# SiLU of the mixer's q, k, v and of the normalised long-conv channels moved from a Tanh plus a Vector multiply to one Silu activation on the Scalar engine

A Trainium2 kernel in raw Bass, reviewed for correctness before it was run.

## The reference

~~~python
import math
import jax, jax.numpy as jnp
from jax import lax
import numpy as np
D_MODEL = 1024
BATCH = 1
SEQ = 512
DEPTH = 2
CHUNK = 64
N_HEADS_DN = 8
HEAD_DIM_DN = 128
KEY_WIDTH = N_HEADS_DN * HEAD_DIM_DN
SHORT_CONV = 4
CONV_CH = D_MODEL
DW_WIDTH = 31
D_FF = 2816
IN_COLS = 4 * KEY_WIDTH + 2 * N_HEADS_DN + 2 * CONV_CH + 2 * D_MODEL
EPS = 1e-6
kernel_name = 'hybrid_gdn_conformer_macaron_trunk'
def rmsnorm(x, w):
    xf = x.astype(jnp.float32)
    y = xf * lax.rsqrt(jnp.mean(xf * xf, axis=-1, keepdims=True) + EPS)
    return (y * w.astype(jnp.float32)).astype(x.dtype)
def l2norm(x):
    xf = x.astype(jnp.float32)
    return xf * lax.rsqrt(jnp.sum(xf * xf, axis=-1, keepdims=True) + EPS)
def swiglu(x, w_gate, w_up, w_down):
    return (jax.nn.silu(x @ w_gate) * (x @ w_up)) @ w_down
def causal_depthwise_conv(x, w):
    width = w.shape[0]
    return lax.conv_general_dilated(
        x, w[:, None, :].astype(x.dtype), window_strides=(1,),
        padding=[(width - 1, 0)], dimension_numbers=('NWC', 'WIO', 'NWC'),
        feature_group_count=x.shape[-1])
def gated_delta_chunked(q, k, v, g, beta):
    bsz, seq, heads, dk = q.shape
    dv = v.shape[-1]
    n_chunks = seq // CHUNK
    def to_chunks(t):
        return t.reshape(bsz, n_chunks, CHUNK, heads, -1).transpose(0, 3, 1, 2, 4)
    q, k, v = to_chunks(q), to_chunks(k), to_chunks(v)
    g = g.reshape(bsz, n_chunks, CHUNK, heads).transpose(0, 3, 1, 2)
    beta = beta.reshape(bsz, n_chunks, CHUNK, heads).transpose(0, 3, 1, 2)
    gc = jnp.cumsum(g, axis=-1)
    idx = jnp.arange(CHUNK)
    strict = idx[:, None] > idx[None, :]
    incl = idx[:, None] >= idx[None, :]
    diff = gc[..., :, None] - gc[..., None, :]
    decay_strict = jnp.exp(jnp.where(strict, diff, -jnp.inf))
    decay_incl = jnp.exp(jnp.where(incl, diff, -jnp.inf))
    kb = k * beta[..., None]
    m = jnp.einsum('bhnid,bhnjd->bhnij', kb, k) * decay_strict
    eye = jnp.eye(CHUNK, dtype=m.dtype)
    rhs = jnp.concatenate([v * beta[..., None], kb * jnp.exp(gc)[..., None]], axis=-1)
    sol = lax.linalg.triangular_solve(eye + m, rhs, left_side=True, lower=True)
    u, w = sol[..., :dv], sol[..., dv:]
    attn = jnp.einsum('bhnid,bhnjd->bhnij', q, k) * decay_incl
    g_last = gc[..., -1]
    qd = q * jnp.exp(gc)[..., None]
    kd = k * jnp.exp(g_last[..., None] - gc)[..., None]
    xs = tuple(jnp.moveaxis(t, 2, 0) for t in (u, w, qd, kd, attn, jnp.exp(g_last)))
    def step(state, inp):
        u_c, w_c, qd_c, kd_c, a_c, eg = inp
        v_new = u_c - jnp.einsum('bhck,bhkv->bhcv', w_c, state)
        o = jnp.einsum('bhck,bhkv->bhcv', qd_c, state) + jnp.einsum('bhij,bhjv->bhiv', a_c, v_new)
        state = state * eg[..., None, None] + jnp.einsum('bhck,bhcv->bhkv', kd_c, v_new)
        return state, o
    s0 = jnp.zeros((bsz, heads, dk, dv), jnp.float32)
    _, o = lax.scan(step, s0, xs)
    return o.transpose(1, 0, 3, 2, 4).reshape(bsz, seq, heads, dv)
def hybrid_mixer(h, w_in, qkv_conv_w, a_log, dt_bias, head_norm, w_a_out,
                 dw_conv_w, dw_conv_b, conv_norm, w_b_out, w_o):
    bsz, seq, _ = h.shape
    proj = h @ w_in
    bounds = np.cumsum([3 * KEY_WIDTH, KEY_WIDTH, N_HEADS_DN, N_HEADS_DN, 2 * CONV_CH]).tolist()
    qkv, g_out, a, b, glu, gates = jnp.split(proj, bounds, axis=-1)
    qkv = jax.nn.silu(causal_depthwise_conv(qkv, qkv_conv_w))
    q, k, v = jnp.split(qkv, 3, axis=-1)
    shp = (bsz, seq, N_HEADS_DN, HEAD_DIM_DN)
    q = l2norm(q.reshape(shp)) * (HEAD_DIM_DN ** -0.5)
    k = l2norm(k.reshape(shp))
    v = v.reshape(shp).astype(jnp.float32)
    beta = jax.nn.sigmoid(b.astype(jnp.float32))
    g = -jnp.exp(a_log.astype(jnp.float32)) * jax.nn.softplus(
        a.astype(jnp.float32) + dt_bias.astype(jnp.float32))
    o = gated_delta_chunked(q, k, v, g, beta)
    o = rmsnorm(o, head_norm) * jax.nn.silu(g_out.reshape(shp).astype(jnp.float32))
    y_a = o.reshape(bsz, seq, KEY_WIDTH).astype(h.dtype) @ w_a_out
    val, gt = jnp.split(glu, 2, axis=-1)
    c = val * jax.nn.sigmoid(gt)
    c = causal_depthwise_conv(c, dw_conv_w) + dw_conv_b
    c = jax.nn.silu(rmsnorm(c, conv_norm))
    y_b = c @ w_b_out
    gate_a, gate_b = jnp.split(gates, 2, axis=-1)
    merged = jax.nn.sigmoid(gate_a) * y_a + jax.nn.sigmoid(gate_b) * y_b
    return merged @ w_o
def setup_inputs(seed: int = 0) -> dict:
    key = jax.random.key(seed)
    ks = jax.random.split(key, 24)
    def nrm(k, shape, scale):
        return jax.random.normal(k, shape, jnp.float32) * scale
    def gain(k, shape):
        return 1.0 + 0.02 * jax.random.normal(k, shape, jnp.float32)
    dt = jnp.exp(jax.random.uniform(ks[9], (DEPTH, N_HEADS_DN), jnp.float32,
                                    minval=float(np.log(1e-3)), maxval=float(np.log(1e-1))))
    return {
        'x': nrm(ks[0], (BATCH, SEQ, D_MODEL), 1.0),
        'ffn1_norm': gain(ks[1], (DEPTH, D_MODEL)),
        'ffn1_w_gate': nrm(ks[2], (DEPTH, D_MODEL, D_FF), D_MODEL ** -0.5),
        'ffn1_w_up': nrm(ks[3], (DEPTH, D_MODEL, D_FF), D_MODEL ** -0.5),
        'ffn1_w_down': nrm(ks[4], (DEPTH, D_FF, D_MODEL), D_FF ** -0.5),
        'mix_norm': gain(ks[5], (DEPTH, D_MODEL)),
        'w_in': nrm(ks[6], (DEPTH, D_MODEL, IN_COLS), D_MODEL ** -0.5),
        'qkv_conv_w': nrm(ks[7], (DEPTH, SHORT_CONV, 3 * KEY_WIDTH), SHORT_CONV ** -0.5),
        'a_log': jnp.log(jax.random.uniform(ks[8], (DEPTH, N_HEADS_DN), jnp.float32,
                                            minval=1.0, maxval=16.0)),
        'dt_bias': dt + jnp.log(-jnp.expm1(-dt)),
        'head_norm': gain(ks[10], (DEPTH, HEAD_DIM_DN)),
        'w_a_out': nrm(ks[11], (DEPTH, KEY_WIDTH, D_MODEL), KEY_WIDTH ** -0.5),
        'dw_conv_w': nrm(ks[12], (DEPTH, DW_WIDTH, CONV_CH), DW_WIDTH ** -0.5),
        'dw_conv_b': nrm(ks[13], (DEPTH, CONV_CH), 0.02),
        'conv_norm': gain(ks[14], (DEPTH, CONV_CH)),
        'w_b_out': nrm(ks[15], (DEPTH, CONV_CH, D_MODEL), CONV_CH ** -0.5),
        'w_o': nrm(ks[16], (DEPTH, D_MODEL, D_MODEL), D_MODEL ** -0.5),
        'ffn2_norm': gain(ks[17], (DEPTH, D_MODEL)),
        'ffn2_w_gate': nrm(ks[18], (DEPTH, D_MODEL, D_FF), D_MODEL ** -0.5),
        'ffn2_w_up': nrm(ks[19], (DEPTH, D_MODEL, D_FF), D_MODEL ** -0.5),
        'ffn2_w_down': nrm(ks[20], (DEPTH, D_FF, D_MODEL), D_FF ** -0.5),
        'final_norm': gain(ks[21], (D_MODEL,)),
    }
def reference(x, ffn1_norm, ffn1_w_gate, ffn1_w_up, ffn1_w_down, mix_norm, w_in,
              qkv_conv_w, a_log, dt_bias, head_norm, w_a_out, dw_conv_w, dw_conv_b,
              conv_norm, w_b_out, w_o, ffn2_norm, ffn2_w_gate, ffn2_w_up, ffn2_w_down,
              final_norm):
    for l in range(DEPTH):
        x = x + 0.5 * swiglu(rmsnorm(x, ffn1_norm[l]), ffn1_w_gate[l], ffn1_w_up[l], ffn1_w_down[l])
        x = x + hybrid_mixer(rmsnorm(x, mix_norm[l]), w_in[l], qkv_conv_w[l], a_log[l], dt_bias[l],
                             head_norm[l], w_a_out[l], dw_conv_w[l], dw_conv_b[l], conv_norm[l],
                             w_b_out[l], w_o[l])
        x = x + 0.5 * swiglu(rmsnorm(x, ffn2_norm[l]), ffn2_w_gate[l], ffn2_w_up[l], ffn2_w_down[l])
    return rmsnorm(x, final_norm)
_drawn_inputs = setup_inputs
def setup_inputs(seed=0):
    import zlib
    import numpy as np
    out = dict(_drawn_inputs(seed))
    spreads = {}
    factors = {'ffn1_norm': 4.189,
     'mix_norm': 3.152,
     'head_norm': 24.451,
     'dw_conv_b': 11.435,
     'conv_norm': 36.358,
     'ffn2_norm': 15.62,
     'final_norm': 20.375}
    for name, (base, spread) in spreads.items():
        noise = np.random.default_rng([zlib.crc32(name.encode()), seed]).standard_normal(out[name].shape)
        drawn = base * np.exp(spread * noise) if base else spread * noise
        out[name] = __import__('jax').numpy.asarray(drawn.astype(out[name].dtype))
    for name, factor in factors.items():
        out[name] = (out[name] * factor).astype(out[name].dtype)
    return out
~~~

## The kernel before

This version passed the check below.

Parts that the change does not touch are left out, as marked.

~~~python
from contextlib import ExitStack
import numpy as np
import concourse.bass as bass
from concourse import mybir
from concourse.alu_op_type import AluOpType as ALU
P = 128
DEPTH, SEQ, D, FF, HEADS = 2, 512, 1024, 2816, 8
KT = D // P
FT = FF // P
NC = SEQ // P
TAPS, SC = 31, 4
CONV = TAPS + 1
EPS = 1e-6
SLOTS = 4
UNIT = KT * P
DSPLIT = [(0, 8), (8, 16), (16, 22)]
F32, F32R = mybir.dt.float32, mybir.dt.float32r
ACT = mybir.ActivationFunctionType
R_F1, R_D1, R_H, R_T, R_O, R_F2, R_D2, R_LAYER = 0, 11, 17, 29, 37, 39, 50, 56
V_F1, V_D1, V_H, V_T, V_O, V_F2, V_D2, V_LAYER = 0, 11, 17, 18, 24, 26, 37, 43
G_LAYER = 13
PRE = 3
T_Q, T_K, T_V, T_G, T_VAL, T_GT, T_GA, T_GB = (KT * i for i in range(8))
C_AB, N_AB = 4 * D, 16
PR_DW, PR_B, PR_CN, PR_F1, PR_MIX, PR_F2, PR_QKV, PR_FIN, PR_N = 0, 31, 32, 33, 34, 35, 36, 48, 49
HALF = SEQ // 2
I_ID, I_INCL, I_CAP, I_UP, I_LV = 0, 1, 2, 3, 4
LEVELS, BASE = 6, 2
SIDE = 2 << BASE
GROUPS = P // SIDE
QUAD = 32
N_CONST = I_LV + LEVELS - BASE
AB_V, AB_G = 15, 13
HS_G, HS_GC, HS_NEG, HS_BETA, HS_KD, HS_GL, HS_N = 0, 1, 2, 3, 4, 5, 6
# ... lines 35 to 53 left out
PE_ORDER = "H H gr kt H kk kq H so H H H vt H H H rows H H H H H H fb H H H H H".split()
for _l in range(BASE, LEVELS):
    PE_ORDER += ("H H H " if BASE < _l < LEVELS - 1 else "H H H H " if _l == LEVELS - 1 else "").split() + f"xt{_l} y{_l} H H H xy{_l}".split()
PE_ORDER += "H H H xtf H H H vn0 H H os0".split()
for _c in range(1, NC):
    PE_ORDER += f"H H p{_c} H H vn{_c} H H H os{_c}".split()
HALVES = 12
LATE = 10
assert PE_ORDER.count("H") == 6 * HALVES, PE_ORDER.count("H")
PE_STEPS = [x for x in PE_ORDER if x not in ("H", "so", "fb")]
PE_TAIL = ["so", "fb"]
DVE_STEPS = ["hs", "kT", "qT", "dmin", "skE", "rden", "bnk2", "neg", "NT", "vT", "diag", "cin", "own"]
DVE_STEPS += [f"z{SIDE - 1}"] + [f"z{_k}{_x}" for _k in range(SIDE - 2, 0, -1) for _x in "pa"] + ["X0", f"yd{BASE}", "attnT"]
DVE_STEPS += [f"yd{_l}" for _l in range(BASE + 1, LEVELS)]
DVE_STEPS += ["vn0", "s0"]
for _c in range(1, NC):
    DVE_STEPS += [f"r{_c}", f"vn{_c}"] + ([f"s{_c}"] if _c < NC - 1 else [])
DVE_TAIL = ["og", "vE", "oF", "olo"]
ACT_STEPS = ["thk", "thq", "thv", "ksq", "eg", "decT", "kd", "near"]
ACT_STEPS += ["n2", "n3", "n4", "n5", "sgc"]
for _l in range(BASE, LEVELS):
    ACT_STEPS += [f"XO{_l}", f"XE{_l}", f"XT{_l}"]
ACT_STEPS += ["XF", "vs", "XTF", "qsq"]
POOL_STEPS = ["qd", "rk"]
ACT_DENSE = ["q_raw", "q_tap", "k_raw", "k_tap", "v_raw", "v_tap", "g_th", "val", "gt_th"]
DVE_DENSE = ["dcol", "q1", "q2", "q3", "k1", "k2", "k3", "v1", "v2", "v3"]
def trunk(nc, x, params_in, ffn1_w_gate, ffn1_w_up, ffn1_w_down, w_in, w_ab, a_log, dt_bias, head_norm, w_a_out, w_b_out, w_o,
          ffn2_w_gate, ffn2_w_up, ffn2_w_down, consts, out):
    ds = bass.ds
    with ExitStack() as ctx:
# ... lines 84 to 103 left out
        vs = sb("vs", [SEQ])
        ssq = sb("ssq", [SEQ])
        sqb = [sb(f"sqb{i}", [SEQ]) for i in range(2)]
        hf = [sb(f"hf{i}", [SEQ]) for i in range(2)]
        hb = [*hf, *sqb]
        YD = sb("YD", [2 * P])
        pcol = sb("pcol", [KT, PR_N])
        nrm = sb("nrm", [4, NC])
        pw = sb("pw", [2, NC])
        hnw = sb("hnw", [1])
        hnh = sb("hnh", [1])
        ncol = sb("ncol", [PR_FIN])
        next_phase()
        arena = place[0]
        x_sq = sb("x_sq", [KT, SEQ])
        place[0] = arena
        act_hi = sb("act_hi", [FT, SEQ], F32R)
        act_lo = sb("act_lo", [FT, SEQ], F32R)
        sg_f, a_f = hf, sqb
# ... lines 123 to 146 left out
        S, R, VN = (sb(n, [P]) for n in ("S", "R", "VN"))
# ... lines 148 to 181 left out
        bank = [ctx.enter_context(nc.psum_tensor(f"bank{i}", [P, SEQ], F32)) for i in range(8)]
        def sem(name):
            return ctx.enter_context(nc.semaphore(name))
# ... lines 185 to 224 left out
        ablo_done = sem("ablo_done")
        ab_pe = sem("ab_pe")
        ab_v = sem("ab_v")
        ab_a = sem("ab_a")
        taps = sem("taps")
        csq_done = sem("csq_done")
        cf_done = sem("cf_done")
        cth_done = sem("cth_done")
        cn_done = sem("cn_done")
        cp_done = sem("cp_done")
        ab_h = sem("ab_h")
        hn_done = sem("hn_done")
        chi_done = sem("chi_done")
        clo_v = sem("clo_v")
        gate_done = sem("gate_done")
        t_done = sem("t_done")
        th_done = sem("th_done")
        ta_done = sem("ta_done")
        mg_done = sem("mg_done")
# ... lines 244 to 268 left out
        X_TILES = 8 + 24 * DEPTH
# ... lines 270 to 277 left out
        NO = {2: (Y, 0), 3: (Y, 1), 4: (thv, 0), 5: (thv, 1)}
# ... lines 279 to 366 left out
        def _(pe):
# ... lines 368 to 482 left out
            for l in range(DEPTH):
# ... lines 484 to 528 left out
                def each(o, a, b, name):
                    for c in range(NC):
                        m = mm(o[:, c * P:c * P + P], a[:, c * P:c * P + P], b[:, c * P:c * P + P])
                    m.then_inc(*pe_dn.step(name))
                def turn(o, a, name):
                    for c in range(NC):
                        m = nc.tensor.transpose(o[:, c * P:c * P + P], a[:, c * P:c * P + P], ident)
                    m.then_inc(*pe_dn.step(name))
                def stage(name, rn):
                    def ve(n, r=rn):
                        pe.wait_ge(ve_dn.sem, ve_dn.after(r, n))
                    def ac(n, r=rn):
                        pe.wait_ge(ac_dn.sem, ac_dn.after(r, n))
                    if name == "gr":
                        ve("hs")
                        for c in range(NC):
                            m = mm(bank[0][:, c * P:c * P + P], whole(hs[:, HS_GC, c:c + 1]), ident, start=(c == 0), stop=(c == NC - 1), is_transpose=True)
                        m.then_inc(*pe_dn.step(name))
                    elif name == "kt":
                        ve("kT")
                        turn(bank[1], kT, name)
                    elif name == "kk":
                        each(bank[2], kT, kT, name)
                    elif name == "kq":
                        ve("qT")
                        each(bank[3], kT, qT, name)
                    elif name == "vt":
                        ve("vT")
                        pe.wait_ge(ve_tl.sem, ve_tl.after(rn - 1, "og"))
                        turn(bank[4], va, name)
                    elif name == "rows":
                        ve("own")
                        mm(bank[2][:, 0:SIDE * wide], cst[:, I_LV, :], own.rearrange("p r f -> p (r f)")).then_inc(*pe_dn.step(name))
                    elif name[0] == "y":
                        lv = int(name[1:])
                        ac(f"n{lv}")
                        ac(f"XE{lv}")
                        t, at = NO[lv]
                        for q in range(2):
                            m = mm(bank[1][:, q * P:q * P + P], t[:, (at * 2 + q) * P:(at * 2 + q + 1) * P], X[:, (2 + q) * P:(3 + q) * P])
                        m.then_inc(*pe_dn.step(name))
                    elif name[:2] == "xy":
                        pass
# ... lines 572 to 575 left out
                    elif name[:2] == "xt":
                        ac(f"XO{name[2:]}")
                        for q in range(2):
                            m = nc.tensor.transpose(bank[2][:, q * P:q * P + P], X[:, q * P:q * P + P], ident)
                        m.then_inc(*pe_dn.step(name))
                    elif name[:2] == "vn":
                        c = int(name[2:])
# ... lines 583 to 585 left out
                        else:
                            ac("XTF")
                        mm(bank[1][:, 0:P], XT[:, c * P:c * P + P], (R[:, :] if c else vs[:, 0:P])).then_inc(*pe_dn.step(name))
                    elif name[:2] == "os":
                        c = int(name[2:])
# ... lines 591 to 697 left out
                N = KT - PRE
# ... lines 699 to 721 left out
        def _(act):
# ... lines 723 to 795 left out
            def hi_half(c, h):
                t = slice(h * (UNIT // 2), (h + 1) * (UNIT // 2))
                act.wait_ge(half_in if c + h == 0 else raw_landed[c], 16)
                act.wait_ge(used, c + 1)
                nc.scalar.activation(w_hi[c][:, t], raw[c][:, t], ACT.Copy).then_inc((half_hi, hi_done)[h], 1)
            act.wait_ge(init, 3)
            nc.scalar.activation(nrm[:, 2:4, :], pw[:, :, :], ACT.Copy, scale=pw[:, 1, 0:1])
# ... lines 803 to 815 left out
            for l in range(DEPTH):
                ffn(l, 0, R_F1, R_D1, 0, 8)
                act.wait_ge(wab_in, l * 64 + 64)
                nc.scalar.activation(wab_hi[:, :, :], wab_raw[:, :, :], ACT.Copy).then_inc(abhi_done, 1)
                def ab_first():
                    act.wait_ge(ab_v, l * AB_V + 4)
                    nc.scalar.activation(abw[:, 1, :, :], abw[:, 1, :, :], ACT.Exp, scale=-1.0).then_inc(ab_a, 1)
                    nc.scalar.activation(abw[:, 5, :, :].rearrange("p h c -> p c h"), ab[:, :, 8:16], ACT.Tanh, scale=0.5).then_inc(ab_a, 1)
                def ab_exps():
                    act.wait_ge(ab_v, l * AB_V + AB_G + 1)
                    act.wait_ge(ab_pe, l * 3 + 3)
                    nc.scalar.activation(abw[:, 2, :, :], hsc[:, :, HS_GC, :], ACT.Exp).then_inc(ab_a, 1)
                    nc.scalar.activation(hsc[:, :, HS_KD, :], abw[:, 0, :, :], ACT.Exp).then_inc(ab_a, 1)
                    nc.scalar.activation(hsc[:, :, HS_GL, :], abw[:, 3, :, :], ACT.Exp).then_inc(ab_a, 1)
                def dense_steps(t, Rd, c0, rd):
                    if rd == l * 8:
                        act.wait_ge(scaled, l * 6 + t + 1)
                    else:
                        act.wait_ge(used, Rd * 4 + (c0 + t + 1 + SLOTS))
                    if rd == l * 8 and t == 3:
                        act.wait_ge(hlo_g, l * 4 + 4)
                        act.wait_ge(hlo_v, l * 4 + 4)
                    bk = bank[6 + t % 2]
                    if rd is None:
                        if t == 0:
                            act.wait_ge(ve_dn.sem, ve_dn.after(l * 8 + 7, "vT"))
                            act.wait_ge(pe_dn.sem, pe_dn.after(l * 8 + 7, "vt"))
                        m = t // 2 + PRE * (t % 2)
                        nc.scalar.activation(mg[:, m, :], bk[:, :], ACT.Tanh, scale=0.5).then_inc(gate_done, 1)
                    elif t < 3:
                        n, dst, acc = (("q", q_raw, qa), ("k", k_raw, ka), ("v", v_raw, va))[t]
                        act.wait_ge(ve_ds.sem, ve_ds.after(rd - 1, f"{n}3"))
                        nc.scalar.activation(dst[:, SC - 1:], bk[:, :], ACT.Copy).then_inc(*ac_ds.step(f"{n}_raw"))
                        act.wait_ge(ve_dn.sem, ve_dn.after(rd - 1, f"{n}T"))
                        if n == "v":
                            act.wait_ge(pe_dn.sem, pe_dn.after(rd - 1, "vt"))
                        act.wait_ge(ve_ds.sem, ve_ds.after(rd, "dcol"))
                        w = PR_QKV + 3 * (SC - 1) + t
                        nc.scalar.activation(acc[:, :], bk[:, :], ACT.Copy, scale=dcol[:, w:w + 1]).then_inc(*ac_ds.step(f"{n}_tap"))
                    elif t == 3:
                        act.wait_ge(ve_cr.sem, ve_cr.after(rd - 1, "craw"))
                        nc.scalar.activation(gth[:, :], bk[:, :], ACT.Tanh, scale=0.5).then_inc(*ac_ds.step("g_th"))
                    elif t == 4:
                        act.wait_ge(ve_cr.sem, ve_cr.after(rd - 1, "craw"))
                        nc.scalar.activation(valb[:, :], bk[:, :], ACT.Copy).then_inc(*ac_ds.step("val"))
                    else:
                        act.wait_ge(ve_sg.sem, ve_sg.after(rd, "sg"))
                        nc.scalar.activation(gth[:, :], bk[:, :], ACT.Tanh, scale=0.5).then_inc(*ac_ds.step("gt_th"))
                def c_square(m, last=False):
                    act.wait_ge(taps, l * (8 * CONV) + (m + 2) * CONV)
                    if m >= 3:
                        act.wait_ge(csq_done, l * 7 + (m - 2))
                    dst = csum if m == 0 else csq[m % 2]
                    nc.scalar.activation(dst[:, :], c_all[:, m, :], ACT.Square).then_inc(cf_done, 1)
                def first_head(dense):
                    Rd, c0, rd = dense
# ... lines 872 to 875 left out
                    norm_hi(l, range(4, KT - 1))
                    nc.scalar.activation(alb[:, 0, :], alb[:, 0, :], ACT.Exp).then_inc(ab_a, 1)
                    hi(Rd, c0 + 5, residue=True)
                    norm_hi(l, range(KT - 1, KT))
# ... lines 880 to 884 left out
                    silu_halves(rd)
                    negative(c0 + 7)
                    dense_steps(4, *dense)
                    hi(Rd, c0 + 8)
                    ab_exps()
                    negative(c0 + 8)
                    front(rd)
                    dense_steps(5, *dense)
                def silu_halves(rd):
                    act.wait_ge(pe_dn.sem, pe_dn.after(rd - 1, "xtf"))
                    act.wait_ge(ve_ds.sem, ve_ds.after(rd, "k3"))
                    nc.scalar.activation(Y[:, :], ka[:, :], ACT.Tanh).then_inc(*ac_dn.step("thk"))
                    nc.scalar.activation(X[:, :], qa[:, :], ACT.Tanh).then_inc(*ac_dn.step("thq"))
                def front(rn):
                    act.wait_ge(ve_ds.sem, ve_ds.after(rn, "v3"))
                    nc.scalar.activation(thv[:, :], va[:, :], ACT.Tanh).then_inc(*ac_dn.step("thv"))
                def o_round(rn):
                    act.wait_ge(ve_tl.sem, ve_tl.after(rn, "oF"))
                    nc.scalar.activation(o_hi[:, rn % HEADS, :], og[:, :], ACT.Copy).then_inc(*ac_tl.step("ohi"))
                def head(dense, rn, held, before=True):
                    Rd, c0, rd = dense
                    gates = rd is None
                    def ve(n, r=rn):
                        act.wait_ge(ve_dn.sem, ve_dn.after(r, n))
                    def pe_(n, r=rn):
                        act.wait_ge(pe_dn.sem, pe_dn.after(r, n))
                    def halves(lv):
                        if lv > BASE:
                            pe_(f"xy{lv - 1}")
                        else:
                            ve("X0")
                        nc.scalar.activation(packed(X, 0, lv), alternate(bank[0], lv, 1), ACT.Copy).then_inc(*ac_dn.step(f"XO{lv}"))
                        nc.scalar.activation(packed(X, 1, lv), alternate(bank[0], lv, 0), ACT.Copy).then_inc(*ac_dn.step(f"XE{lv}"))
                    def turned(lv):
                        pe_(f"xt{lv}")
                        nc.scalar.activation(XT[:, 0:2 * P], bank[2][:, 0:2 * P], ACT.Copy).then_inc(*ac_dn.step(f"XT{lv}"))
                    def odd_columns(lv):
                        nc.scalar.activation(packed(*NO[lv], lv), alternate(NT, lv, 1), ACT.Copy).then_inc(*ac_dn.step(f"n{lv}"))
                    def first_tap(j):
                        if j == 0:
                            act.wait_ge(ve_cr.sem, ve_cr.after(rn, "craw"))
                            nc.scalar.activation(cacc[0][:, :], c_raw[:, 0:SEQ], ACT.Identity, bias=ncol[:, PR_B:PR_B + 1], scale=ncol[:, 0:1]).then_inc(taps, 1)
                        else:
                            nc.scalar.activation(cacc[1][:, :], c_raw[:, 1:1 + SEQ], ACT.Copy, scale=ncol[:, 1:2]).then_inc(taps, 1)
                    def squares(*ms):
                        if gates:
                            for m in ms:
                                c_square(m)
                    pe_("kt")
                    for c in range(NC):
                        a = nc.scalar.activation(vs[:, c * P:c * P + P], bank[1][:, c * P:c * P + P], ACT.Square, accum_out=ksum[:, c:c + 1])
                    a.then_inc(*ac_dn.step("ksq"))
                    ve("dmin")
                    nc.scalar.activation(qd[:, :], bank[0][:, :], ACT.Exp).then_inc(*ac_dn.step("eg"))
                    nc.scalar.activation(dec[:, :], dec[:, :], ACT.Exp).then_inc(*ac_dn.step("decT"))
                    for c in range(NC):
                        a = nc.scalar.activation(kd[:, c * P:c * P + P], bank[1][:, c * P:c * P + P], ACT.Copy, scale=hs[:, HS_KD, c:c + 1])
                    a.then_inc(*ac_dn.step("kd"))
                    ve("NT")
                    for q in range(P // QUAD):
                        w = slice(q * QUAD, q * QUAD + QUAD)
                        a = nc.scalar.activation(near[w], chunked(NT)[w, :, w], ACT.Copy)
                    a.then_inc(*ac_dn.step("near"))
                    odd_columns(2)
                    odd_columns(3)
                    hi(*held)
                    ve("vT")
                    odd_columns(4)
                    odd_columns(5)
                    negative(held[1])
                    act.wait_ge(ve_tl.sem, ve_tl.after(rn - 1, "og"))
                    act.wait_ge(ve_sg.sem, ve_sg.after(rn, "sg"))
                    nc.scalar.activation(sgc[:, :], sgn[:, :], ACT.Copy).then_inc(*ac_dn.step("sgc"))
                    dense_steps(0, *dense)
                    hi(Rd, c0 + 4)
                    halves(2)
# ... lines 961 to 976 left out
                    pe_(f"xy{LEVELS - 1}")
                    nc.scalar.activation(X[:, :], bank[0][:, :], ACT.Copy).then_inc(*ac_dn.step("XF"))
                    act.wait_ge(po_dn.sem, po_dn.after(rn, "rk"))
                    pe_("vt")
                    act.wait_ge(ac_dn.sem, ac_dn.after(rn, "ksq"))
                    for c in range(NC):
                        a = nc.scalar.activation(vs[:, c * P:c * P + P], bank[4][:, c * P:c * P + P], ACT.Copy, scale=sm[:, 3, c:c + 1])
                    a.then_inc(*ac_dn.step("vs"))
                    pe_("xtf")
                    nc.scalar.activation(XT[:, :], bank[3][:, :], ACT.Copy).then_inc(*ac_dn.step("XTF"))
                    negative(c0 + 5)
                    squares(2, 3)
# ... lines 989 to 994 left out
                    squares(6)
                    nc.scalar.activation(NT[:, :], qT[:, :], ACT.Square, scale=float(np.sqrt(P * EPS))).then_inc(*ac_dn.step("qsq"))
                    squares(KT - 1)
                    if not gates:
# ... lines 999 to 1001 left out
                    pe_("os3")
                    nc.scalar.activation(attn[:, :], bank[4][:, :], ACT.Square, scale=float(np.sqrt(1.0 / P))).then_inc(*ac_tl.step("osq"))
                    if gates:
                        hi(Rd, c0 + 9)
                Rh = l * R_LAYER + R_H
                first_head((Rh, 0, l * 8))
                head((Rh, 6, l * 8 + 1), l * 8, (Rh, 9), before=False)
                for p in range(3):
                    for half in range(2):
                        head((Rh + p * 3 + 3, 6 * half, l * 8 + p * 2 + (2 + half)), l * 8 + p * 2 + (1 + half),
                             (Rh + (p + half) * 3, 15 - 6 * half))
                Rt = l * R_LAYER + R_T
                head((Rt, 0, None), l * 8 + 7, (Rh + 9, 15))
                def c_tanh(k):
                    act.wait_ge(cn_done, l * 8 + (k + 1))
                    if k >= 2:
                        act.wait_ge(cp_done, l * 8 + (k - 1))
                    nc.scalar.activation(cth[k % 2][:, :], hb[k % 4][:, :], ACT.Tanh).then_inc(cth_done, 1)
                c_tanh(0)
                for k in range(KT):
                    if k < KT - 1:
                        c_tanh(k + 1)
                    act.wait_ge(cp_done, l * 8 + (k + 1))
                    nc.scalar.activation(c_hi[:, k, :], hb[k % 4][:, :], ACT.Copy).then_inc(chi_done, 1)
                    if k == 1:
                        o_round(l * 8 + 7)
                for c in range(10, 16):
                    hi(Rt, c)
                N = KT - PRE
                def mg_round(k):
                    act.wait_ge(mg_done, l * 8 + (k + 2))
                    nc.scalar.activation(mg_hi[:, k, :], mg[:, k, :], ACT.Copy).then_inc(mghi_done, 1)
                def gates(m, last=False):
                    Rd = l * R_LAYER + m + (R_T + 3)
                    for c in range(4):
# ... lines 1037 to 1040 left out
                        if c < 2:
                            act.wait_ge(used, Rd * 4 + (c + 1 + SLOTS))
                            act.wait_ge(clo_v, l * 8 + 8)
                            act.wait_ge(ta_done, l * (2 * N) + m * 2 + (c + 1))
                            nc.scalar.activation((thA, thB)[c][:, :], bank[c][:, :], ACT.Tanh, scale=0.5).then_inc(th_done, 1)
                        hi(Rd, c + 4)
                with act.Fori(0, N - 1) as m:
# ... lines 1048 to 1058 left out
        def _(dve):
            tt, ts, stt = nc.vector.tensor_tensor, nc.vector.tensor_scalar, nc.vector.scalar_tensor_tensor
            def lo(Rd, Vd, c):
                dve.wait_ge(hi_done, Rd * 4 + (c + 1))
                tt(w_lo[c % SLOTS][:, :], raw[c % SLOTS][:, :], w_hi[c % SLOTS][:, :].bitcast(F32), ALU.subtract).then_inc(lo_v, 1)
            def norm_factor(nf, bk=6):
                dve.wait_ge(stat, nf + 1)
# ... lines 1066 to 1196 left out
            for l in range(DEPTH):
# ... lines 1198 to 1302 left out
                def head(dense, hn, rn, before=True):
# ... lines 1304 to 1379 left out
                    def near_blocks():
                        ac("near")
                        tt(near, near, cst[:, I_UP:I_UP + 1, 0:QUAD].broadcast_to([P, NC, QUAD]), ALU.mult).then_inc(*ve_dn.step("diag"))
                        ts(c_out[:, :, SIDE - 1:SIDE], unit_col[:, SIDE - 1:SIDE].rearrange("p (c i) -> p c i", c=1).broadcast_to([P, NC, 1]),
                           1.0, None, ALU.mult)
                        me("diag")
                        nc.vector.tensor_reduce(c_in.rearrange("p (c i) -> p c i", c=NC), near.rearrange("p c (b i) -> p c i b", i=SIDE),
                                                mybir.AxisListType.X, ALU.add).then_inc(*ve_dn.step("cin"))
                        me("cin")
                        tt(own, c_in.rearrange("p (r f) -> p r f", r=1).broadcast_to([P, SIDE, wide]),
                           unit_col.rearrange("p (r f) -> p r f", f=1).broadcast_to([P, SIDE, wide]), ALU.mult).then_inc(*ve_dn.step("own"))
                    def near_inverse(behind):
                        pe_("rows")
                        k = SIDE - 1
                        stt(out=c_out[:, :, 0:k], in0=rows[:, :, 0:k, k], scalar=unit_col[:, k:k + 1],
                            in1=unit_col[:, 0:k].rearrange("p (c i) -> p c i", c=1).broadcast_to([P, NC, k]), op0=ALU.mult, op1=ALU.add).then_inc(*ve_dn.step(f"z{k}"))
                        for k in range(SIDE - 2, 0, -1):
                            me(f"z{k + 1}" + "a" * (k < SIDE - 2))
                            prod = part[:, 0:NC * k].rearrange("p (c i) -> p c i", c=NC)
                            tt(prod, rows[:, :, 0:k, k], c_out[:, :, k:k + 1].broadcast_to([P, NC, k]), ALU.mult).then_inc(*ve_dn.step(f"z{k}p"))
                            put(behind.get(k, ()))
                            me(f"z{k}p")
                            tt(c_out[:, :, 0:k], c_out[:, :, 0:k], prod, ALU.add).then_inc(*ve_dn.step(f"z{k}a"))
                        me("z1a")
                        ac("eg")
                        tt(bank[0][:, :].rearrange("p (c b i) -> p c b i", c=NC, i=SIDE),
                           c_out.rearrange("p c (o i) -> p c o i", o=1).broadcast_to([P, NC, GROUPS, SIDE]),
                           cst[:, I_LV:I_LV + 1, :].rearrange("p o (b i) -> p o b i", i=SIDE).broadcast_to([P, NC, GROUPS, SIDE]),
                           ALU.mult).then_inc(*ve_dn.step("X0"))
                    def level(lv):
                        if dn:
                            pe_(f"y{lv}")
                            tt(YD[:, :].rearrange("p (q c) -> p q c", q=2), bank[1][:, 0:2 * P].rearrange("p (q c) -> p q c", q=2),
                               cst[:, I_LV + lv - BASE:I_LV + lv - BASE + 1, :].broadcast_to([P, 2, P]), ALU.mult).then_inc(*ve_dn.step(f"yd{lv}"))
                        put(behind[lv])
                        if not dense and lv == 4:
                            c_sum()
                    if dn:
                        me("vn3", rn - 1)
                        dve.wait_ge(ab_v, (l + 1) * AB_V)
                        ts(hs[:, :, :], hsc[:, hn, :, :], 1.0, None, ALU.mult).then_inc(*ve_dn.step("hs"))
                        def act_of(n, src, dst, th):
                            ac(f"th{n}")
                            stt(out=dst[:, :], in0=th[:, :], scalar=1.0, in1=src[:, :], op0=ALU.add, op1=ALU.mult).then_inc(*ve_dn.step(f"{n}T"))
                        act_of("k", ka, kT, Y)
                        act_of("q", qa, qT, X)
                        late_tap()
                        late_tap()
                        pe_("gr")
                        for c in range(NC):
                            a = stt(out=dec[:, c * P:c * P + P], in0=bank[0][:, c * P:c * P + P], scalar=hs[:, HS_GC, c:c + 1], in1=cst[:, I_CAP, :],
                                    op0=ALU.subtract, op1=ALU.min)
                        a.then_inc(*ve_dn.step("dmin"))
                        if before:
                            tail("og", rn - 1)
                        ac("ksq")
                        ts(sm[:, 0, :], ksum[:, :], EPS, None, ALU.add).then_inc(*ve_dn.step("skE"))
                        me("skE")
                        nc.vector.reciprocal(sm[:, 1, :], sm[:, 0, :]).then_inc(*ve_dn.step("rden"))
                        me("rden")
                        tt(sm[:, 2, :], sm[:, 1, :], hs[:, HS_BETA, :], ALU.mult).then_inc(*ve_dn.step("bnk2"))
                        me("bnk2")
                        ts(sm[:, 6, :], sm[:, 2, :], -1.0, None, ALU.mult).then_inc(*ve_dn.step("neg"))
                        me("neg")
                        ac("decT")
                        pe_("kk")
                        if before:
                            dve.wait_ge(po_tl.sem, po_tl.after(rn - 1, "sum"))
                        for c in range(NC):
                            t = slice(c * P, c * P + P)
                            a = stt(out=NT[:, t], in0=bank[2][:, t], scalar=sm[:, 6, c:c + 1], in1=dec[:, t], op0=ALU.mult, op1=ALU.mult)
                        a.then_inc(*ve_dn.step("NT"))
                        if before:
                            tail("vE", rn - 1)
                        act_of("v", va, va, thv)
                        near_blocks()
                    if dense and dn:
                        columns(*dense)
                    put("l")
                    if dn:
                        near_inverse(inside)
                    put(ahead)
                    for lv in range(BASE, LEVELS):
                        level(lv)
                    if not dn:
                        silu_gate()
                    else:
                        for c in range(NC):
                            t = slice(c * P, c * P + P)
                            if c:
                                pe_(f"p{c}")
                                stt(out=R[:, :], in0=bank[0][:, 0:P], scalar=hs[:, HS_NEG, c:c + 1], in1=vs[:, t],
                                    op0=ALU.mult, op1=ALU.add).then_inc(*ve_dn.step(f"r{c}"))
                                put("t" if dense or c == 1 else "s")
                            pe_(f"vn{c}")
                            ts(VN[:, :], bank[1][:, 0:P], sm[:, 2, c:c + 1], None, ALU.mult).then_inc(*ve_dn.step(f"vn{c}"))
                            put(("tt", "gt", "tt", "")[c])
                            if c < NC - 1:
                                pe_(f"os{c}")
                                if c == 0:
                                    ts(S[:, :], bank[2][:, 0:P], 1.0, None, ALU.mult).then_inc(*ve_dn.step("s0"))
                                else:
                                    me(f"s{c - 1}")
                                    stt(out=S[:, :], in0=S[:, :], scalar=hs[:, HS_GL, c:c + 1], in1=bank[2][:, 0:P],
                                        op0=ALU.mult, op1=ALU.add).then_inc(*ve_dn.step(f"s{c}"))
                                put("t" if dense else "s")
                        fill(CONV)
# ... lines 1487 to 1503 left out
                dve.wait_ge(const_in, 16)
                head((l * 8 + 1, 1), 0, l * 8, before=False)
                for p in range(3):
                    for half in range(2):
                        head((l * 8 + p * 2 + (2 + half), p * 2 + (2 + half)), p * 2 + (1 + half), l * 8 + p * 2 + (1 + half))
                head(None, 7, l * 8 + 7)
                last, Rt = l * 8 + 7, l * R_LAYER + R_T
                def c_norm(k):
                    if k >= 4:
                        dve.wait_ge(clo_v, l * 8 + (k - 3))
                    stt(out=hb[k % 4][:, :], in0=c_all[:, k, :], scalar=pcol[:, k, PR_CN:PR_CN + 1], in1=bank[6][:, :],
                        op0=ALU.mult, op1=ALU.mult).then_inc(cn_done, 1)
                def c_silu(k):
                    dve.wait_ge(cth_done, l * 8 + (k + 1))
                    stt(out=hb[k % 4][:, :], in0=cth[k % 2][:, :], scalar=1.0, in1=hb[k % 4][:, :], op0=ALU.add, op1=ALU.mult).then_inc(cp_done, 1)
                def c_rest(k):
                    dve.wait_ge(chi_done, l * 8 + (k + 1))
                    tt(c_lo[:, k, :], hb[k % 4][:, :], c_hi[:, k, :].bitcast(F32), ALU.subtract).then_inc(clo_v, 1)
                def gated(n):
                    dve.wait_ge(used, Rt * 4 + (2 * PRE + n + 1 + SLOTS))
                    dve.wait_ge(gate_done, (l + 1) * (2 * PRE))
                    stt(out=mg[:, n, :], in0=mg[:, n, :], scalar=1.0, in1=bank[n][:, :], op0=ALU.add, op1=ALU.mult).then_inc(t_done, 1)
                dve.wait_ge(stat, l * 4 + 3)
                ts(nrm[:, 0, :], bank[5][:, 8:8 + NC], 1.0 / D, EPS, ALU.mult, ALU.add).then_inc(var_done, 1)
                tail("og", last)
                lo(Rt, None, 8)
                lo(Rt, None, 9)
                dve.wait_ge(bc, l * 4 + 3)
                c_norm(0)
                c_norm(1)
                tail("vE", last)
                for k in range(KT):
                    if k < KT - 1:
                        c_silu(k)
                    if k + 2 < KT:
                        c_norm(k + 2)
                    elif k == KT - 2:
                        c_silu(KT - 1)
                    c_rest(k)
                    if k == 1:
                        tail("oF", last)
                    if k == 3:
                        tail("olo", last, 7)
                lo(Rt, None, 10)
                gated(0)
                lo(Rt, None, 11)
                for n in range(1, 2 * PRE):
# ... lines 1551 to 1556 left out
                N = KT - PRE
                def mg_rest(k):
                    dve.wait_ge(mghi_done, l * 8 + (k + 1))
                    tt(mg_lo[:, k, :], mg[:, k, :], mg_hi[:, k, :].bitcast(F32), ALU.subtract).then_inc(mglo_v, 1)
                def gates(m, last=False):
                    Rd = l * R_LAYER + m + (R_T + 3)
# ... lines 1563 to 1667 left out
WEIGHTS = ["ffn1_w_gate", "ffn1_w_up", "ffn1_w_down", "w_in", "w_a_out", "w_b_out", "w_o", "ffn2_w_gate", "ffn2_w_up", "ffn2_w_down"]
_INS = ["x", "params_in", "ffn1_w_gate", "ffn1_w_up", "ffn1_w_down", "w_in", "w_ab", "a_log", "dt_bias", "head_norm", "w_a_out", "w_b_out", "w_o",
# ... lines 1670 to 1688 left out
def kernel(**inputs):
# ... lines 1690 to 1693 left out
    for name, a in laid_out(inputs).items():
        arrays[f"in_{name}"] = a
        args.append(nc.dram_tensor(f"in_{name}", a.shape, mybir.dt.from_np(a.dtype), kind="ExternalInput").ap())
    out = nc.dram_tensor("out_x", (2, P, KT, HALF), F32, kind="ExternalOutput").ap()
# ... lines 1698 to 1701 left out
~~~

## The change

The q, k and v convolution results and the normalised conv channels are kept at half scale, and their SiLU was formed as `(tanh(h) + 1) * h` by a Scalar Tanh followed by a Vector op. The change forms it with a single `ACT.Silu, scale=2.0` on the Scalar engine, writing `kT`, `qT`, `va` and `cth` directly. This takes the second pass off the Vector engine and removes the `cp_done` handshake. A one-column Exp into a scratch tile `first` starts each head, so that the switch back to the Exp table overlaps the wait for PE.

~~~diff
--- before.py
+++ after.py
@@ -61,16 +61,16 @@
 LATE = 10
 assert PE_ORDER.count("H") == 6 * HALVES, PE_ORDER.count("H")
 PE_STEPS = [x for x in PE_ORDER if x not in ("H", "so", "fb")]
 PE_TAIL = ["so", "fb"]
-DVE_STEPS = ["hs", "kT", "qT", "dmin", "skE", "rden", "bnk2", "neg", "NT", "vT", "diag", "cin", "own"]
+DVE_STEPS = ["hs", "dmin", "skE", "rden", "bnk2", "neg", "NT", "diag", "cin", "own"]
 DVE_STEPS += [f"z{SIDE - 1}"] + [f"z{_k}{_x}" for _k in range(SIDE - 2, 0, -1) for _x in "pa"] + ["X0", f"yd{BASE}", "attnT"]
 DVE_STEPS += [f"yd{_l}" for _l in range(BASE + 1, LEVELS)]
 DVE_STEPS += ["vn0", "s0"]
 for _c in range(1, NC):
     DVE_STEPS += [f"r{_c}", f"vn{_c}"] + ([f"s{_c}"] if _c < NC - 1 else [])
 DVE_TAIL = ["og", "vE", "oF", "olo"]
-ACT_STEPS = ["thk", "thq", "thv", "ksq", "eg", "decT", "kd", "near"]
+ACT_STEPS = ["kT", "qT", "vT", "ksq", "eg", "decT", "kd", "near"]
 ACT_STEPS += ["n2", "n3", "n4", "n5", "sgc"]
 for _l in range(BASE, LEVELS):
     ACT_STEPS += [f"XO{_l}", f"XE{_l}", f"XT{_l}"]
 ACT_STEPS += ["XF", "vs", "XTF", "qsq"]
@@ -109,8 +109,9 @@
         YD = sb("YD", [2 * P])
         pcol = sb("pcol", [KT, PR_N])
         nrm = sb("nrm", [4, NC])
         pw = sb("pw", [2, NC])
+        first = sb("first", [1])
         hnw = sb("hnw", [1])
         hnh = sb("hnh", [1])
         ncol = sb("ncol", [PR_FIN])
         next_phase()
@@ -230,9 +231,8 @@
         csq_done = sem("csq_done")
         cf_done = sem("cf_done")
         cth_done = sem("cth_done")
         cn_done = sem("cn_done")
-        cp_done = sem("cp_done")
         ab_h = sem("ab_h")
         hn_done = sem("hn_done")
         chi_done = sem("chi_done")
         clo_v = sem("clo_v")
@@ -544,17 +544,17 @@
                         for c in range(NC):
                             m = mm(bank[0][:, c * P:c * P + P], whole(hs[:, HS_GC, c:c + 1]), ident, start=(c == 0), stop=(c == NC - 1), is_transpose=True)
                         m.then_inc(*pe_dn.step(name))
                     elif name == "kt":
-                        ve("kT")
+                        ac("kT")
                         turn(bank[1], kT, name)
                     elif name == "kk":
                         each(bank[2], kT, kT, name)
                     elif name == "kq":
-                        ve("qT")
+                        ac("qT")
                         each(bank[3], kT, qT, name)
                     elif name == "vt":
-                        ve("vT")
+                        ac("vT")
                         pe.wait_ge(ve_tl.sem, ve_tl.after(rn - 1, "og"))
                         turn(bank[4], va, name)
                     elif name == "rows":
                         ve("own")
@@ -837,17 +837,17 @@
                         act.wait_ge(hlo_v, l * 4 + 4)
                     bk = bank[6 + t % 2]
                     if rd is None:
                         if t == 0:
-                            act.wait_ge(ve_dn.sem, ve_dn.after(l * 8 + 7, "vT"))
+                            act.wait_ge(ac_dn.sem, ac_dn.after(l * 8 + 7, "vT"))
                             act.wait_ge(pe_dn.sem, pe_dn.after(l * 8 + 7, "vt"))
                         m = t // 2 + PRE * (t % 2)
                         nc.scalar.activation(mg[:, m, :], bk[:, :], ACT.Tanh, scale=0.5).then_inc(gate_done, 1)
                     elif t < 3:
                         n, dst, acc = (("q", q_raw, qa), ("k", k_raw, ka), ("v", v_raw, va))[t]
                         act.wait_ge(ve_ds.sem, ve_ds.after(rd - 1, f"{n}3"))
                         nc.scalar.activation(dst[:, SC - 1:], bk[:, :], ACT.Copy).then_inc(*ac_ds.step(f"{n}_raw"))
-                        act.wait_ge(ve_dn.sem, ve_dn.after(rd - 1, f"{n}T"))
+                        act.wait_ge(ac_dn.sem, ac_dn.after(rd - 1, f"{n}T"))
                         if n == "v":
                             act.wait_ge(pe_dn.sem, pe_dn.after(rd - 1, "vt"))
                         act.wait_ge(ve_ds.sem, ve_ds.after(rd, "dcol"))
                         w = PR_QKV + 3 * (SC - 1) + t
@@ -890,15 +890,15 @@
                     negative(c0 + 8)
                     front(rd)
                     dense_steps(5, *dense)
                 def silu_halves(rd):
-                    act.wait_ge(pe_dn.sem, pe_dn.after(rd - 1, "xtf"))
+                    act.wait_ge(pe_dn.sem, pe_dn.after(rd - 1, f"p{NC - 1}"))
                     act.wait_ge(ve_ds.sem, ve_ds.after(rd, "k3"))
-                    nc.scalar.activation(Y[:, :], ka[:, :], ACT.Tanh).then_inc(*ac_dn.step("thk"))
-                    nc.scalar.activation(X[:, :], qa[:, :], ACT.Tanh).then_inc(*ac_dn.step("thq"))
+                    nc.scalar.activation(kT[:, :], ka[:, :], ACT.Silu, scale=2.0).then_inc(*ac_dn.step("kT"))
+                    nc.scalar.activation(qT[:, :], qa[:, :], ACT.Silu, scale=2.0).then_inc(*ac_dn.step("qT"))
                 def front(rn):
                     act.wait_ge(ve_ds.sem, ve_ds.after(rn, "v3"))
-                    nc.scalar.activation(thv[:, :], va[:, :], ACT.Tanh).then_inc(*ac_dn.step("thv"))
+                    nc.scalar.activation(va[:, :], va[:, :], ACT.Silu, scale=2.0).then_inc(*ac_dn.step("vT"))
                 def o_round(rn):
                     act.wait_ge(ve_tl.sem, ve_tl.after(rn, "oF"))
                     nc.scalar.activation(o_hi[:, rn % HEADS, :], og[:, :], ACT.Copy).then_inc(*ac_tl.step("ohi"))
                 def head(dense, rn, held, before=True):
@@ -929,8 +929,9 @@
                     def squares(*ms):
                         if gates:
                             for m in ms:
                                 c_square(m)
+                    nc.scalar.activation(first[:, :], pw[:, 0, 0:1], ACT.Exp)
                     pe_("kt")
                     for c in range(NC):
                         a = nc.scalar.activation(vs[:, c * P:c * P + P], bank[1][:, c * P:c * P + P], ACT.Square, accum_out=ksum[:, c:c + 1])
                     a.then_inc(*ac_dn.step("ksq"))
@@ -947,9 +948,8 @@
                     a.then_inc(*ac_dn.step("near"))
                     odd_columns(2)
                     odd_columns(3)
                     hi(*held)
-                    ve("vT")
                     odd_columns(4)
                     odd_columns(5)
                     negative(held[1])
                     act.wait_ge(ve_tl.sem, ve_tl.after(rn - 1, "og"))
@@ -1011,19 +1011,19 @@
                         head((Rh + p * 3 + 3, 6 * half, l * 8 + p * 2 + (2 + half)), l * 8 + p * 2 + (1 + half),
                              (Rh + (p + half) * 3, 15 - 6 * half))
                 Rt = l * R_LAYER + R_T
                 head((Rt, 0, None), l * 8 + 7, (Rh + 9, 15))
-                def c_tanh(k):
+                def c_silu(k):
                     act.wait_ge(cn_done, l * 8 + (k + 1))
                     if k >= 2:
-                        act.wait_ge(cp_done, l * 8 + (k - 1))
-                    nc.scalar.activation(cth[k % 2][:, :], hb[k % 4][:, :], ACT.Tanh).then_inc(cth_done, 1)
-                c_tanh(0)
+                        act.wait_ge(clo_v, l * 8 + (k - 1))
+                    nc.scalar.activation(cth[k % 2][:, :], hb[k % 4][:, :], ACT.Silu, scale=2.0).then_inc(cth_done, 1)
+                c_silu(0)
                 for k in range(KT):
                     if k < KT - 1:
-                        c_tanh(k + 1)
-                    act.wait_ge(cp_done, l * 8 + (k + 1))
-                    nc.scalar.activation(c_hi[:, k, :], hb[k % 4][:, :], ACT.Copy).then_inc(chi_done, 1)
+                        c_silu(k + 1)
+                    act.wait_ge(cth_done, l * 8 + (k + 1))
+                    nc.scalar.activation(c_hi[:, k, :], cth[k % 2][:, :], ACT.Copy).then_inc(chi_done, 1)
                     if k == 1:
                         o_round(l * 8 + 7)
                 for c in range(10, 16):
                     hi(Rt, c)
@@ -1417,13 +1417,8 @@
                     if dn:
                         me("vn3", rn - 1)
                         dve.wait_ge(ab_v, (l + 1) * AB_V)
                         ts(hs[:, :, :], hsc[:, hn, :, :], 1.0, None, ALU.mult).then_inc(*ve_dn.step("hs"))
-                        def act_of(n, src, dst, th):
-                            ac(f"th{n}")
-                            stt(out=dst[:, :], in0=th[:, :], scalar=1.0, in1=src[:, :], op0=ALU.add, op1=ALU.mult).then_inc(*ve_dn.step(f"{n}T"))
-                        act_of("k", ka, kT, Y)
-                        act_of("q", qa, qT, X)
                         late_tap()
                         late_tap()
                         pe_("gr")
                         for c in range(NC):
@@ -1450,9 +1445,8 @@
                             a = stt(out=NT[:, t], in0=bank[2][:, t], scalar=sm[:, 6, c:c + 1], in1=dec[:, t], op0=ALU.mult, op1=ALU.mult)
                         a.then_inc(*ve_dn.step("NT"))
                         if before:
                             tail("vE", rn - 1)
-                        act_of("v", va, va, thv)
                         near_blocks()
                     if dense and dn:
                         columns(*dense)
                     put("l")
@@ -1509,17 +1503,14 @@
                 head(None, 7, l * 8 + 7)
                 last, Rt = l * 8 + 7, l * R_LAYER + R_T
                 def c_norm(k):
                     if k >= 4:
-                        dve.wait_ge(clo_v, l * 8 + (k - 3))
+                        dve.wait_ge(cth_done, l * 8 + (k - 3))
                     stt(out=hb[k % 4][:, :], in0=c_all[:, k, :], scalar=pcol[:, k, PR_CN:PR_CN + 1], in1=bank[6][:, :],
                         op0=ALU.mult, op1=ALU.mult).then_inc(cn_done, 1)
-                def c_silu(k):
-                    dve.wait_ge(cth_done, l * 8 + (k + 1))
-                    stt(out=hb[k % 4][:, :], in0=cth[k % 2][:, :], scalar=1.0, in1=hb[k % 4][:, :], op0=ALU.add, op1=ALU.mult).then_inc(cp_done, 1)
                 def c_rest(k):
                     dve.wait_ge(chi_done, l * 8 + (k + 1))
-                    tt(c_lo[:, k, :], hb[k % 4][:, :], c_hi[:, k, :].bitcast(F32), ALU.subtract).then_inc(clo_v, 1)
+                    tt(c_lo[:, k, :], cth[k % 2][:, :], c_hi[:, k, :].bitcast(F32), ALU.subtract).then_inc(clo_v, 1)
                 def gated(n):
                     dve.wait_ge(used, Rt * 4 + (2 * PRE + n + 1 + SLOTS))
                     dve.wait_ge(gate_done, (l + 1) * (2 * PRE))
                     stt(out=mg[:, n, :], in0=mg[:, n, :], scalar=1.0, in1=bank[n][:, :], op0=ALU.add, op1=ALU.mult).then_inc(t_done, 1)
@@ -1532,14 +1523,10 @@
                 c_norm(0)
                 c_norm(1)
                 tail("vE", last)
                 for k in range(KT):
-                    if k < KT - 1:
-                        c_silu(k)
                     if k + 2 < KT:
                         c_norm(k + 2)
-                    elif k == KT - 2:
-                        c_silu(KT - 1)
                     c_rest(k)
                     if k == 1:
                         tail("oF", last)
                     if k == 3:
~~~

## The check

The check is the build for the chip, then a run in the instruction-level simulator with its race detector on. The run must end, and the outputs must be finite and agree with the reference within bounds. The ways it can end:

A. it passes
B. a data race: two accesses to the same memory (SBUF, PSUM or DRAM) that nothing orders, a PSUM bank conflict among them
C. a semaphore race: a wait that different increments can meet, or an increment or clear that is not ordered with a wait and can change what the wait sees
D. deadlock or hang: instructions wait on each other for ever, whether the build finds the cycle, the simulator stops, or the run times out
E. NaN or inf turns up in an output or on the way
F. wrong values: finite, but they differ from the reference by more than the check allows
G. a read of memory that was never written or still holds another tile's data, or an access out of bounds
H. the build refuses the kernel: no space, an operand or instruction that the hardware rules do not allow, or a check of the builder such as low-precision accumulation
I. the chip stops the program with an error

## The review, before the run

**Numerics.** The old result is `h*(1+tanh h)`. The new one is `2h*sigmoid(2h)`, which is the same function. Large negative conv channels saturate to zero. `first` takes Exp of `pw`, which `nrm` already reads after `init`, and nobody reads `first`.

**Step counts.** `kT`, `qT`, `vT` take the first three places of `ACT_STEPS`, where `thk`, `thq`, `thv` stood, and the issue order is the same. The three names leave `DVE_STEPS` together with their three instructions, so the offsets from `after` stay consistent. Every visible user of the old names is converted.

**kT and qT, now written at the end of the previous head.**
- By step order, `silu_halves(rd)` must come after `qsq` of head rd-1.
- Readers of `kT` are PE `kt`, `kk`, `kq` and, by the algebra, `p1` to `p3`. The new wait is on `p3`.
- Readers of `qT` are PE `kq`, Pool `qd` and ACT `qsq`. `os0` should need `qd` and precedes `p3` on PE. `qsq` is earlier on the same queue.
- ACT's own read of `qT` in `qsq` is ordered through PE `kq`, then the `xy` waits.

**Deadlock through the p3 wait.** `PE_ORDER` has 67 of its 72 H's before `p3`, so PE is 7 halves into dense tile 5. That tile needs bank 7 drained from tile 3 and weight chunk `c0+5`. `negative(c0 + 5)` is visible before this point. The drain of tile 3 sits in omitted lines, and the three lines after `if not gates:` have no room for all the remaining drains. The chain to `p3` also needs XTF and `vs`, both earlier on ACT. No cycle found.

**PSUM banks that the Vector kT/qT/vT waits used to guard.**
- Bank 1: `kt` now waits only on ACT, but PE `gr` comes first with `ve("hs")`. `hs` follows `me("vn3", rn - 1)`, so `vn3` has been read. The same chain protects `vs` before `ksq`.
- Bank 2: `s2` precedes `hs` on Vector.
- Bank 3: `vn0` of the previous head already waited for XTF.
- Bank 4: `vt` may now run before Vector reaches NT. It keeps the explicit wait on `og`. The ACT read in `osq` is covered because PE `so`, which consumes those squares, precedes `vt`. This holds if `so` writes a bank other than 4.

**X, Y, thv.** These are now only scratch for the inverse. Their PE readers finish before ACT's waits on `xy` and `xtf`. Dropping `ve("vT")` before `odd_columns(4)` is sound because no Vector instruction reads `thv` any more. `halves` rewrites all of X.

**va and mg.** The in-place Silu waits for `v3`, and `v_tap` waits for `vt`. For `mg`, ACT has already waited for Vector's NT, so only `vE` loses its ordering, and it should not touch that area.

**Conv channels.**
- `c_silu(k)` overwrites `cth[k % 2]` after `clo_v >= l*8+k-1`, which is `c_rest(k-2)`. That in turn waited for the `c_hi` copy.
- `c_hi` waits on `cth_done >= l*8+k+1`, a self-wait that orders the read after the write.
- `c_norm(k)` reuses `hb[k % 4]` after `cth_done >= l*8+k-3`, which is `c_silu(k-4)`, now the only reader.
- Trip k on ACT needs `c_norm(k+1)` and `c_rest(k-1)`, both from Vector trip k-1. Vector trip k needs `c_hi(k)`. `o_round` at k=1 needs `oF`, issued after `c_rest(1)`. There is no cycle, and each count is 8 per layer.

**Repeated writes of `first`.** Between two heads ACT waits on its own later `ksq`, so they are ordered. The tile is one column wide.

**Least trust.** The omitted Pool and PE lines deserve it: a leftover Vector `qT` or `cp_done` reference would stop the build. The bank used by `so` comes next.

A 0.83, B 0.05, C 0.01, D 0.03, E 0.01, F 0.02, G 0.01, H 0.04, I 0.00

Forecast: A

## The result

The version failed with a data race.

~~~text
RaceCondition: Single-core race (core 0)
WRITE(qT_99) without proper synchronization with prior op READ(qT_99) which is Activation instruction #229, but this WRITE is only synchronized with Activation instructions through #223.
Prior Instruction I-10333 : ACT Activation out=[dt.float32@NT_105_set:[[512, 128], [1, 512]]] in=[dt.float32@qT_99_set:[[512, 128], [1, 512]], 0, 0.01131370849898476, 0] func=ActivationFunctionType.Square  update:S[ac_dn]++1
Current Instruction I-10337 : ACT Activation out=[dt.float32@qT_99_set:[[512, 128], [1, 512]]] in=[dt.float32@qa_91_set:[[512, 128], [1, 512]], 0, 2, 0] func=ActivationFunctionType.Silu  update:S[ac_dn]++1
~~~

## The repair

A later version passed the same check. Against the failing version:

~~~diff
--- before.py
+++ after.py
@@ -888,18 +888,19 @@
                     hi(Rd, c0 + 8)
                     ab_exps()
                     negative(c0 + 8)
                     front(rd)
                     dense_steps(5, *dense)
                 def silu_halves(rd):
                     act.wait_ge(pe_dn.sem, pe_dn.after(rd - 1, f"p{NC - 1}"))
                     act.wait_ge(ve_ds.sem, ve_ds.after(rd, "k3"))
                     nc.scalar.activation(kT[:, :], ka[:, :], ACT.Silu, scale=2.0).then_inc(*ac_dn.step("kT"))
+                    act.wait_ge(ac_dn.sem, ac_dn.after(rd - 1, "qsq"))
                     nc.scalar.activation(qT[:, :], qa[:, :], ACT.Silu, scale=2.0).then_inc(*ac_dn.step("qT"))
                 def front(rn):
                     act.wait_ge(ve_ds.sem, ve_ds.after(rn, "v3"))
                     nc.scalar.activation(va[:, :], va[:, :], ACT.Silu, scale=2.0).then_inc(*ac_dn.step("vT"))
                 def o_round(rn):
                     act.wait_ge(ve_tl.sem, ve_tl.after(rn, "oF"))
                     nc.scalar.activation(o_hi[:, rn % HEADS, :], og[:, :], ACT.Copy).then_inc(*ac_tl.step("ohi"))
                 def head(dense, rn, held, before=True):
                     Rd, c0, rd = dense
~~~

## Why

**The fault.** In the failing version the Scalar engine both reads `qT` for one head and writes it for the next. The two instructions have no wait between them that covers the read.

The read is the step that `ACT_STEPS` names last in a head: `nc.scalar.activation(NT[:, :], qT[:, :], ACT.Square, scale=float(np.sqrt(P * EPS))).then_inc(*ac_dn.step("qsq"))`. The message's prior instruction matches it: a Square of `qT` into `NT`, scale 0.0113137, which is sqrt(128e-6).

The write is `nc.scalar.activation(qT[:, :], qa[:, :], ACT.Silu, scale=2.0).then_inc(*ac_dn.step("qT"))` in `silu_halves(rd)`. It matches the current instruction, a Silu of `qa` into `qT` with scale 2.

**What stood before the write.** `silu_halves` has two waits. One is for PE's `p3` of the previous head, the other for Vector's `k3` of this one. Such a wait covers only the Scalar work that PE or Vector had itself waited for, directly or through another engine. The message says that reach ends at Scalar instruction #223, while the read is #229. Being earlier in the Scalar program does not count as finished for the race detector.

**How the old version was ordered.** Vector wrote `qT` in `act_of("q", qa, qT, X)` after `ac("thq")`. `ACT_STEPS` has 29 names. `qsq` is the 29th of a round and `thq` was the 2nd of the next, on the same counter. With rounds counted from zero, `after` puts `qsq` of round r at 29(r+2) and `thq` of the next round at 29(r+2)+2. Waiting for `thq` therefore also waited for `qsq`.

That wait looked like a wait for the tanh value, but it also protected the old `qT`. The change removed it together with the Vector instruction.

**The repair.** It adds one line before the `qT` write: `act.wait_ge(ac_dn.sem, ac_dn.after(rd - 1, "qsq"))`. The Scalar engine now waits until its own Square has completed and incremented `ac_dn`. This cures the missing order in the checker's terms: it is a real wait on the very read that was named. It adds no cycle, because in the flagged pair the Square is the prior Scalar instruction and already precedes the new wait. The later version passed the check.

**Lines without a part in it.**
- `kT` needs no such line. Its visible readers, `kt` and `kk`/`kq`, are on PE, and its write follows the `p3` wait.
- The in-place Silu of `va`, the removal of `cp_done`, the new `c_silu` on the Scalar engine, the Exp into `first` and the renamed steps are untouched by the repair, and the repaired version passed with them.

**What is not settled.** The message does not say which head is meant. The shown lines do not let #223 be tied to a particular instruction, nor show which wait gave that reach. Whether `silu_halves` follows `qsq` directly sits in lines left out. Whether a different placement, such as the wait before the `kT` write, would serve as well was not run.

## On a chip

Nothing shown demonstrates harm on a chip, and there the fault may well be harmless. The Trainium skill's page "ScalarE: Activation LUTs" gives an immediate-operand ACTIVATE on 512 columns about 186 + 0.833·512 ≈ 612 ns and an overlap of about 93 ns between neighbours, and the `kT` Silu lies between the read and the write. That is an inference, not run; the pages report stale same-engine reads after writes, but state no measured rule for a write after a read.

## The review in hindsight

The review found the right pair of instructions and then dismissed it. Listing the readers of `qT`, it wrote "`qsq` is earlier on the same queue" and closed the case. The assumption was that program order on the Scalar engine orders a read before a later write. The race detector asks for a wait.

The next bullet, "ACT's own read of `qT` in `qsq` is ordered through PE `kq`, then the `xy` waits", closes only the other direction: the read after this head's write.

The visible code showed places where this kernel does not rely on queue order. The Scalar engine waits on its own counter with `act.wait_ge(ac_dn.sem, ac_dn.after(rn, "ksq"))` before it rewrites `vs`, and Vector uses `me("skE")` and its like throughout. The review itself called the wait on `cth_done` "a self-wait that orders the read after the write".

Asking what `ac("thq")` had covered besides the tanh would have shown it too: its count on `ac_dn`, like that of `ac("thk")` just before it, lies past the count of `qsq`.

The PSUM, deadlock and conv-channel sections were not contradicted by the repaired run.

## What to carry to other kernels

When an instruction moves to another engine, list every earlier reader and writer of its destination again and name the wait that covers each, including those on the engine it moves to. A wait that is deleted with the old instruction may have protected an older reader as well as fetched an operand, because a later count on a semaphore that one in-order engine raises step by step includes that engine's earlier steps. Being earlier on the same queue did not satisfy the race detector here; a wait on the engine's own semaphore did.
